# A change to a kernel

A Trainium2 kernel in raw Bass. Each change is traced through the code before it is run; then its result is given, and at the end why.

## The inputs

From the reference program:

~~~python
D_MODEL = 1024
BATCH = 1
SEQ = 256
DEPTH = 1
GDN_HEADS = 8
GDN_HEAD_DIM = 128
GDN_WIDTH = GDN_HEADS * GDN_HEAD_DIM
SSD_HEADS = 16
SSD_HEAD_DIM = 64
SSD_WIDTH = SSD_HEADS * SSD_HEAD_DIM
SSD_GROUPS = 2
SSD_STATE = 128
BC_WIDTH = SSD_GROUPS * SSD_STATE
MIX_WIDTH = GDN_WIDTH + SSD_WIDTH
CONV_K = 7
CHUNK = 64
N_EXPERTS = 16
EXPERT_FF = 512
EC_FACTOR = 2
EPS = 1e-6
DT_MIN = 1e-3
DT_MAX = 0.1
CONV_CH = 3 * GDN_WIDTH + SSD_WIDTH + 2 * BC_WIDTH
GATE_CH = GDN_WIDTH + SSD_WIDTH
SCALAR_CH = 4 * GDN_HEADS + 2 * SSD_HEADS
PROJ_OUT = CONV_CH + GATE_CH + SCALAR_CH
F32 = jnp.float32
DEPTH_2 = 2
BLOCK = 128
NEG = -1e30
MLA_HEADS = 8
MLA_Q_RANK = 256
MLA_KV_RANK = 128
MLA_NOPE = 64
MLA_ROPE = 32
MLA_V = 64
MLA_WIDTH = MLA_HEADS * MLA_V
ROPE_THETA = 10000.0
SWA_HEADS = 8
SWA_KV_HEADS = 2
SWA_GROUP = SWA_HEADS // SWA_KV_HEADS
SWA_HEAD_DIM = 64
SWA_WINDOW = 128
SWA_WIDTH = SWA_HEADS * SWA_HEAD_DIM
SWA_KV_WIDTH = SWA_KV_HEADS * SWA_HEAD_DIM
N_BRANCH = 3
def setup_inputs(seed=0):
    out = dict(first_inputs(seed))
    for name, value in second_inputs(seed + 1).items():
        if name != "x":
            out[name + "_2"] = value
    return out
def setup_inputs(seed=0):
    import zlib
    import numpy as np
    out = dict(_drawn_inputs(seed))
    spreads = {}
    factors = {'conv_b': 3.408,
     'gdn_norm_w': 4.728,
     'ssd_D': 5.606,
     'ssd_norm_w': 3.967,
     'norm2_w': 3.921,
     'b_ada_2': 2.773,
     'g_q_2': 8.0,
     'g_kv_2': 3.103,
     'sink_2': 28.578,
     'lam_k1_2': 8.0,
     'lam_k2_2': 19.842,
     'lam_q2_2': 2.817,
     'g_sub_2': 3.165}
    for name, (base, spread) in spreads.items():
        noise = np.random.default_rng([zlib.crc32(name.encode()), seed]).standard_normal(out[name].shape)
        drawn = base * np.exp(spread * noise) if base else spread * noise
        out[name] = __import__('jax').numpy.asarray(drawn.astype(out[name].dtype))
    for name, factor in factors.items():
        out[name] = (out[name] * factor).astype(out[name].dtype)
    return out
~~~

## The kernel

This version passes the check below. Parts that the changes do not touch are left out, as marked.

~~~python
import math
from contextlib import ExitStack
import concourse.bass as bass
from concourse import mybir
import numpy as np
P = 128
F32 = mybir.dt.float32
F32R = mybir.dt.float32r
ALU = mybir.AluOpType
ACT = mybir.ActivationFunctionType
AX_X = mybir.AxisListType.X
EPS = 1e-6
T = 256
TT = T // P
D = 1024
DK = D // P
GH, GD = 8, 128
SH, SP_ = 16, 64
SG = 2
# ... lines 20 to 30 left out
NE, CAP, FF = 16, 32, 512
EG = P // CAP
L2 = 2
HM, NOPE, ROPE, VM = 8, 64, 32, 64
QK_M = NOPE + ROPE
HS, KVS, DS = 8, 2, 64
HD, DD = 4, 64
# ... lines 38 to 43 left out
BIAS_W = 3 * P
# ... lines 45 to 64 left out
MODS = 3 * DK
V_GSUB = V_BADA + L2 * MODS
V_C = V_GSUB + L2
class Steps:
    def __init__(self, sem, names):
        self.sem, self.names, self.n = sem, names.split(), 0
    def at(self, name, r=0):
        return r * len(self.names) + self.names.index(name) + 1
    def one(self, name):
        due = self.names[self.n % len(self.names)]
        assert due == name, (due, name)
        self.n += 1
        return 1
# ... lines 78 to 146 left out
def hybrid_kernel(nc, A, out, scratch):
# ... lines 148 to 154 left out
    with ctx:
        def sem(name):
            return ctx.enter_context(nc.semaphore(name))
# ... lines 158 to 163 left out
        bank = [ctx.enter_context(nc.psum_tensor(f"bank{i}", [P, 512], F32)) for i in range(8)]
# ... lines 165 to 172 left out
        xres = sb("xres", TT, D)
# ... lines 174 to 176 left out
        small = sb("small", 64)
# ... lines 178 to 184 left out
        with ExitStack() as st:
# ... lines 186 to 219 left out
            xn = w_hi[0][:].rearrange("p (t d) -> p t d", t=TT)
# ... lines 221 to 254 left out
        bias = sb("bias", HS + HD, BIAS_W, where=post)
# ... lines 256 to 259 left out
        with ExitStack() as st:
# ... lines 261 to 263 left out
            hid = sb("hid", 2, FF, where=st)
            hidT = sb("hidT", 2, FF, where=st)
            routes = sb("routes", 4 * T + TT * NE + 8, where=st)
            f_norm = routes[:, 0:D]
# ... lines 268 to 290 left out
        with ExitStack() as st:
            y = sb("y", TT, D, where=st)
            xn3 = y
# ... lines 294 to 310 left out
            gs = sb("gs", TT, D, where=st)
# ... lines 312 to 344 left out
        def parts(block):
            name, i, k0, nk, c0, n = block
# ... lines 347 to 355 left out
        hi_done, lo_done = Steps(sem("hi_done"), "piece"), Steps(sem("lo_done"), "piece")
# ... lines 357 to 377 left out
        front_pe = Steps(sem("front_pe"), "cols x0 x1 x2 x3 scal cs rows")
        front_act = Steps(sem("front_act"), "rms n0 n1 n2 n3 n4 n5 n6 n7 beta lnd eg ed")
        front_dve = Steps(sem("front_dve"), "cols xn0 xn1 g gc halves rows done")
        masks_in = sem("masks_in")
        margins, front_sz, front_sl = sem("margins"), sem("front_sz"), sem("front_sl")
        conv_pe = Steps(sem("conv_pe"), "pair")
# ... lines 384 to 391 left out
        norm_sq = Steps(sem("norm_sq"), "pair")
        norm_pe = Steps(sem("norm_pe"), "pair")
        norm_act = Steps(sem("norm_act"), "pair")
        norm_dve = Steps(sem("norm_dve"), "pair")
        nat_pe = Steps(sem("nat_pe"), "bank")
        nat_out = Steps(sem("nat_out"), "bank")
        NAT = [(vnat, VT0, t, q) for t in range(TT) for q in range(2)] \
# ... lines 399 to 425 left out
        mix_gdn, mix_ssd = Steps(sem("mix_gdn"), "pair"), Steps(sem("mix_ssd"), "mixed")
# ... lines 427 to 448 left out
        rt_dve = Steps(sem("rt_dve"), "same n3 sums max aff mask sel0 sel1 selw")
        rt_pe = Steps(sem("rt_pe"), "x0 x1 x2 x3 sums logits affT posn")
        rt_pool = Steps(sem("rt_pool"), "lo0 lo1")
        gat_pe = Steps(sem("gat_pe"), "k")
# ... lines 453 to 465 stand in the diff
        ln_pe = Steps(sem("ln_pe"), "x0 x1 x2 x3")
        xs_dve, os_dve = Steps(sem("xs_dve"), "x0 x1 x2 x3 y0 y1 y2 y3"), Steps(sem("os_dve"), "bank")
        pj_pe, pj_act = Steps(sem("pj_pe"), "job"), Steps(sem("pj_act"), "job")
        mp_act = Steps(sem("mp_act"), "rms c0 c1")
# ... lines 470 to 482 left out
        w2_dve = Steps(sem("w2_dve"), "x0 x1")
# ... lines 484 to 524 left out
        def _(sp):
            sp.dma_start(xres[:], A["x"][0].rearrange("(t p) d -> p t d", p=P)).then_inc(load_x, 16)
            sp.dma_start(eye[:], A["tri"][:, 0, :]).then_inc(load_eye, 16)
            for i, (name, at, lo, n) in enumerate(ROW_LOADS):
                sp.dma_start(rows[at % P:at % P + n, at // P, :], A[name + "_rows"][lo:lo + n, :]).then_inc(load_rows, 16)
            sp.dma_start(wscal[:], A["w_in"][0].rearrange("(k p) n -> p k n", p=P)[:, :, PROJ - SCAL:PROJ]
                         ).then_inc(load_small, 16)
            for dst, name in ((brow, "dtb"), (arow, "alog"), (drow, "ssd_D")):
                lo = 0
                for part in (A[name] if isinstance(A[name], list) else [A[name]]):
                    n = part.shape[-1]
                    sp.dma_start(dst[:, lo:lo + n], part.to_broadcast([P, n])).then_inc(load_small, 16)
                    lo += n
            for n, (name, _, _, nk, _, w) in enumerate(plan):
                if slot[n] in slot[:n]:
                    sp.wait_ge(*block_free(max(m for m in range(n) if slot[m] == slot[n])))
                if n == n1:
                    sp.wait_ge(mix_ssd.sem, 1)
                if n >= n1 and slot[n] in (RING - 1, IN_MIXED) and slot[n] not in slot[n1:n]:
                    sp.wait_ge(out_pe.sem, 4)
                if n >= n1 and slot[n] == IN_GATES and slot[n] not in slot[n1:n]:
                    sp.wait_ge(mixT_pe.sem, 8)
                if slot[n] == IN_TOKENS:
                    sp.wait_ge(rt_pe.sem, rt_pe.at("sums"))
                if n == n2 + 3:
                    sp.wait_ge(table_out, 16)
                    for q in range(P // COPIES):
                        falling = bass.AP(tensor=tables.tensor, offset=P - 1 - q * COPIES,
                                          ap=[[(HS + HD) * 2 * T - 1, COPIES], [2 * T, HS + HD], [1, BIAS_W]])
                        sp.dma_start(bias[q * COPIES:(q + 1) * COPIES], falling).then_inc(bias_in, 16)
                for i, src in enumerate(parts(plan[n])):
# ... lines 556 to 561 left out
                    sp.dma_start(dst, src).then_inc(landed[slot[n]], 16)
                if n == 0:
                    sp.dma_start(tri[:], A["tri"]).then_inc(load_tri, 16)
                if n == 1:
                    for i in range(2):
                        sp.dma_start(w_r[:, :, i * NE:(i + 1) * NE], A["w_router"][0].rearrange("(k p) e -> p k e", p=P)
                                     ).then_inc(load_router, 16)
                    for src, at, n_rows in LATE_ROW_LOADS:
# ... lines 570 to 576 stand in the diff
                sp.dma_start(out[0, t * P:(t + 1) * P, half * COLW:(half + 1) * COLW], xres[:, t, half * COLW:(half + 1) * COLW]
                             ).then_inc(stored, 16)
            sp.wait_ge(stored, 4 * 16)
        @block.tensor
        def _(pe):
            taken = [0]
            def take(name):
# ... lines 584 to 586 left out
                assert got == name, (got, name)
# ... lines 588 to 593 left out
            def block_read():
                pending.append((used, 1))
            def part_read():
                pending.append((hi_read, 1))
            part = [0]
            def take_split(name):
                n = taken[0]
# ... lines 601 to 610 stand in the diff
                if pending:
                    ins.then_inc(*pending.pop(0))
                return ins
            def mm(o, lhsT, rhs, start=True, stop=True):
                return release(nc.tensor.matmul(o, lhsT, rhs, start=start, stop=stop))
# ... lines 616 to 640 left out
            def conv_tiles(pair, w, j):
                b = pair % 4
                if pair >= 4:
                    pe.wait_ge(conv_in.sem, 2 * (pair - 4) + 2)
# ... lines 645 to 648 left out
                last.then_inc(conv_pe.sem, conv_pe.one("pair"))
# ... lines 650 to 722 left out
            def nat_bank(i):
                dst, t0, t, q = NAT[i]
# ... lines 725 to 752 left out
            pe.wait_ge(front_dve.sem, front_dve.at("done"))
# ... lines 754 to 848 left out
                    last.then_inc(p_.sem, p_.one("S"))
# ... lines 850 to 852 left out
                    pe.wait_ge(a_.sem, a_.at("S", r))
# ... lines 854 to 1027 left out
            combined = [(i, g) for g in range(NE // EG - 1) for i in range(3)] + [(3, g) for g in range(NE // EG - 1)]
            def combine(i, g):
                t, half = i // 2, i % 2
                return mm(cmb_bank[i][:], selwT[:, g, t * P:(t + 1) * P], ysb[g][:, half * 512:(half + 1) * 512],
                          g == 0, g == NE // EG - 1)
            def combine_next():
                if combined[0] == (0, 0):
                    pe.wait_ge(pre_dve.sem, pre_dve.at("f1"))
                if combined[0] == (0, NE // EG - 2):
                    pe.wait_ge(ex_dve.sem, ex_dve.at("y0", NE // EG - 2))
                    pe.wait_ge(ex_act.sem, ex_act.at("y1", NE // EG - 2))
                combine(*combined.pop(0))
            for gi in range(NE // EG):
                if gi:
                    pe.wait_ge(ex_dve.sem, ex_dve.at("h", gi - 1))
                for pair in range(2):
                    for i_block, (name, k0) in enumerate(pair_order(gi * EG + 2 * pair)):
                        o = ("w_gate", "w_up").index(name)
                        w = take(name)
                        for k in range(DK // 2):
                            if gi == pair == 0 and i_block in (0, 2):
                                pe.wait_ge(gat_act.sem, k0 + k + 1)
                            for i in range(2):
                                j = 2 * pair + i
                                e = gi * EG + j
                                last = mm(bank[o][j * CAP:(j + 1) * CAP, :], xsT[:, k0 + k, e * CAP:(e + 1) * CAP],
                                          w[i][:, k, :], k0 + k == 0, k0 + k == DK - 1)
                        block_read()
                        if gi == pair == 0 and i_block == 1:
                            gather(4)
                        if gi == NE // EG - 1:
                            combine_next()
                        if pair and k0:
                            last.then_inc(ex_pe.sem, ex_pe.one(("gate", "up")[o]))
                    if gi == 0 and pair == 0:
# ... lines 1063 to 1068 stand in the diff
                last.then_inc(ex_pe.sem, ex_pe.one("hT"))
                pe.wait_ge(ex_act.sem, ex_act.at("hT", gi))
                if gi:
                    pe.wait_ge(ex_dve.sem, ex_dve.at("y0", gi - 1))
                    pe.wait_ge(ex_act.sem, ex_act.at("y1", gi - 1))
                for pair in range(2):
                    for k0 in range(0, FF // P, 2):
                        w = take("w_down")
                        for half in range(2):
                            for k in range(2):
                                for i in range(2):
                                    j = 2 * pair + i
                                    at = (k0 + k) * P + j * CAP
                                    last = mm(bank[4 + half][j * CAP:(j + 1) * CAP, :], hidT[:, gi % 2, at:at + CAP],
                                              w[i][:, k, half * 512:(half + 1) * 512], k0 + k == 0, k0 + k == FF // P - 1)
# ... lines 1084 to 1094 stand in the diff
                return [v[index] for v in pair]
            every = slice(None)
            def job_bank(ahead=0):
                n = pj_pe.n + ahead
                _, j = branch_of(n)
# ... lines 1100 to 1102 left out
            def channel_job(w, n, o):
                for i in range(n // P):
                    for k in range(DK):
                        last = mm3(o[:, i * T:(i + 1) * T], at(w, every, k, slice(i * P, (i + 1) * P)), at(xs, every, k),
                                   k == 0, k == DK - 1)
                last.then_inc(pj_pe.sem, pj_pe.one("job"))
            def gate_sums(w, t, c, o):
                for k in range(DK):
                    last = mm3(o[:, c * T:(c + 1) * T], at(xs, every, k, slice(t * P, (t + 1) * P)), at(w, every, k),
# ... lines 1112 to 1115 left out
            def gate_early(c, t):
                if (c, t) == (0, 0):
                    take_split("w_in_2")
                if t == 0:
                    early[c] = next_part()
# ... lines 1121 to 1123 left out
            def normed_transposes(l, t):
                pe.wait_ge(ln_dve.sem, ln_dve.at(f"xn{t}", l))
                for i in range(2):
                    for j in range(4):
                        k = 4 * i + j
                        last = tr(q4(bank[2 * t + i], j), xn3[:, t, k * P:(k + 1) * P])
                    last.then_inc(ln_pe.sem, ln_pe.one(f"x{2 * t + i}"))
            def first_jobs(l, t, sections):
                pe.wait_ge(xs_dve.sem, xs_dve.at(f"x{2 * t}", l))
                if l:
                    pe.wait_ge(w2_dve.sem, w2_dve.at(f"x{t}", l - 1))
                for ws, (kind, lo, n, _, _) in zip(sections, proj_jobs(0)[t]):
                    o = job_bank()
                    if t == 0:
                        m = take_split("w_in_2")
                    else:
# ... lines 1140 to 1149 stand in the diff
                            part_read()
                        elif ws is sections[1] and c == 0:
                            normed_transposes(l, 1)
                    last.then_inc(pj_pe.sem, pj_pe.one("job"))
            for l in range(L2):
# ... lines 1155 to 1159 left out
                for b in range(3):
# ... lines 1161 to 1164 left out
                    for section in proj_jobs(b)[1:] if b else []:
                        m = take_split("w_in_2")
                        if section[0][0] == "T" and m > 1:
                            for _, _, n, _, _ in section:
                                o = job_bank()
                                channel_job(next_part(), n, o)
# ... lines 1171 to 1233 left out
                            last.then_inc(tq_pe.sem, tq_pe.one("bank"))
# ... lines 1235 to 1307 left out
                        last.then_inc(ot_pe.sem, ot_pe.one("bank"))
# ... lines 1309 to 1325 left out
                        last.then_inc(ot_pe.sem, ot_pe.one("bank"))
# ... lines 1327 to 1331 left out
                    ws = []
# ... lines 1333 to 1352 left out
                        last.then_inc(yt_pe.sem, yt_pe.one("bank"))
                pe.wait_ge(gt_act.sem, groups_end(3 * l + 2))
                ws = []
# ... lines 1356 to 1372 left out
        def _(act):
            n_chain = [0]
            def link(ins):
                n_chain[0] += 1
                ins.then_inc(act_chain, 1)
                act.wait_ge(act_chain, n_chain[0])
            def f(o, i, fn, scale=1.0, bias=0.0, **kw):
                return nc.scalar.activation(o, i, fn, scale=scale, bias=bias, **kw)
            def warm(fn):
                f(small[:, 20:21], one32[:], fn)
            def rms(ssq, r, n):
                return f(r, ssq, ACT.Sqrt, scale=1.0 / n, bias=EPS)
# ... lines 1385 to 1387 left out
            rms(small[:, 0:2], small[:, 2:4], D).then_inc(front_act.sem, front_act.one("rms"))
# ... lines 1389 to 1427 left out
            for n in range(CT):
# ... lines 1429 to 1436 left out
                f(acc[:, i, :], raw[:, i, 0:T], ACT.Identity, scale=cols[:, V_CW + n:V_CW + n + 1],
                  bias=cols[:, V_CB + n:V_CB + n + 1]).then_inc(conv_tap0.sem, 1)
                if n in conv_mine(True):
                    if conv_mine(True).index(n):
                        act.wait_ge(conv_pool.sem, conv_mine(True).index(n))
# ... lines 1442 to 1458 left out
            def nat_copy(i):
                dst, t0, t, q = NAT[i]
# ... lines 1461 to 1465 left out
                f(o, v, ACT.Copy).then_inc(nat_out.sem, 1)
            gate_tile_out(0, 0)
            act.wait_ge(front_dve.sem, front_dve.at("done"))
            for h in range(GH):
# ... lines 1470 to 1472 left out
                for c in range(TT):
                    for d in range(2):
                        i = 2 * c + d
                        last = f(E[h % 4][:, i, :], bank[DECAY[h % 4]][:, i * P:(i + 1) * P], ACT.Exp,
                                 bias=nbias[:, c, d * GH + h:d * GH + h + 1])
# ... lines 1478 to 1493 left out
            def delta_squares(r):
                for s in range(2):
                    h = 2 * r + s
                    act.wait_ge(gdn_dve[s].sem, gdn_dve[s].at("o", r))
                    for t in range(TT):
                        last = f(cT[:, h, t * P:(t + 1) * P], onat[:, t, h * GD:(h + 1) * GD], ACT.Square,
                                 accum_out=small[:, 8 + t * GH + h:9 + t * GH + h])
                return last
            for r in range(GH // 2):
# ... lines 1503 to 1507 left out
                def rows_out(n):
                    act.wait_ge(ada_pe.sem, ada_pe.at("rows", n))
                    f(ntmp[:, n % 2, :], bank[6][:], ACT.Copy).then_inc(ada_act.sem, ada_act.one("rows"))
# ... lines 1511 to 1514 left out
                for s, h, p_, d_, a_, o_ in each():
                    act.wait_ge(p_.sem, p_.at("X5", r))
                    f(X[s], bank[1 + 3 * s][:].rearrange("p (i n) -> p i n", i=4), ACT.Copy).then_inc(a_.sem, a_.one("X5"))
                rows_out(n2_)
                for s, h, p_, d_, a_, o_ in each():
                    act.wait_ge(p_.sem, p_.at("Y6", r))
                    f(Y[s], bank[2 + 3 * s][:].rearrange("p (i n) -> p i n", i=4), ACT.Copy).then_inc(a_.sem, a_.one("Y6"))
# ... lines 1522 to 1526 left out
                    act.wait_ge(p_.sem, p_.at("S", r))
                    f(LT[:, h, 2:4, :], bank[3 * s][:, 0:2 * P].rearrange("p (i n) -> p i n", i=2), ACT.Copy
                      ).then_inc(a_.sem, a_.one("S"))
                for s, h, p_, d_, a_, o_ in each():
                    act.wait_ge(p_.sem, p_.at("Q2", r))
                    for i, (c, d) in enumerate(((1, 0), (0, 1))):
                        last = f(QS[s][:, c, :], bank[6 + s][:, i * P:(i + 1) * P], ACT.Copy,
                                 scale=eg[:, c, d * GH + h:d * GH + h + 1])
# ... lines 1535 to 1545 left out
            def state_copy(v):
                act.wait_ge(ssds_pe.sem, ssds_pe.at("h", v))
                f(hst[v % 2], bank[3][:], ACT.Copy).then_inc(ssds_act.sem, 1)
            ssd_exps(0)
            act.wait_ge(ssdh_pe.sem, 1)
            f(cbs.rearrange("p g n -> p (g n)"), bank[0][:], ACT.Copy).then_inc(ssdh_act.sem, ssdh_act.one("cb"))
# ... lines 1552 to 1555 left out
            def mix_copy(i):
# ... lines 1557 to 1560 left out
                if i < 4:
                    last = f(mixT_hi[0][:, 2 * i:2 * i + 2, :], b[:].rearrange("p (a n) -> p a n", a=2), ACT.Copy,
                             scale=cols[:, V_GDN:V_GDN + 1])
# ... lines 1564 to 1568 left out
            def out_high(q):
# ... lines 1570 to 1572 left out
                f(hi, raw_, ACT.Copy).then_inc(wo_hi.sem, wo_hi.one("piece"))
# ... lines 1574 to 1581 left out
            def state_squares(gi):
                act.wait_ge(mix_gated, gi + 1)
                n = MIX // 2 // SG
                for c in range(TT):
                    last = f(sq_out[:, c, gi * n:(gi + 1) * n], ynat[:, c, gi * n:(gi + 1) * n], ACT.Square,
                             accum_out=small[:, 24 + c * SG + gi:25 + c * SG + gi])
# ... lines 1588 to 1598 left out
            def token_squares(q):
                half, t = q // 2, q % 2
                act.wait_ge(out_dve.sem, q + 1)
                return f(xn2[:, t, half * COLW:(half + 1) * COLW], xres[:, t, half * COLW:(half + 1) * COLW], ACT.Square,
                         scale=1.0 / math.sqrt(D), accum_out=small[:, q:q + 1])
# ... lines 1604 to 1617 left out
            def high_part(t):
                f(xn2[:, t, :], xres[:, t, :], ACT.Copy, scale=small[:, 6 + t:7 + t])
                f(xn2_hi[:, t, :], xres[:, t, :], ACT.Copy, scale=small[:, 6 + t:7 + t]).then_inc(rt_act.sem, rt_act.one(f"hi{t}"))
            act.wait_ge(rt_dve.sem, rt_dve.at("max"))
            for t in range(TT):
                last = f(aff[:, t, :], aff[:, t, :], ACT.Exp, scale=small[:, 6 + t:7 + t], accum_out=stat[:, 2 + t:3 + t])
# ... lines 1624 to 1626 left out
            for k in range(DK):
                act.wait_ge(gat_pe.sem, k + 1)
                f(xsT[:, k, :], bank[4 + k % 4][:], ACT.Copy, scale=n2_rows[:, k:k + 1]).then_inc(gat_act.sem, 1)
            act.wait_ge(pre_dve.sem, pre_dve.at("lam"))
            f(lsum[:], lsum[:], ACT.Exp).then_inc(pre_act.sem, pre_act.one("lam"))
            for gi in range(NE // EG):
                act.wait_ge(ex_pe.sem, ex_pe.at("gate", gi))
                if gi >= 2:
                    act.wait_ge(ex_pe.sem, ex_pe.at("hT", gi - 2))
                f(hid[:, gi % 2, :], bank[0][:], ACT.Silu).then_inc(ex_act.sem, ex_act.one("silu"))
                act.wait_ge(ex_pe.sem, ex_pe.at("hT", gi))
                f(hidT[:, gi % 2, :], bank[2][:], ACT.Copy).then_inc(ex_act.sem, ex_act.one("hT"))
# ... lines 1639 to 1648 stand in the diff
                for dst, lo, hi, fn, s in job[4]:
# ... lines 1650 to 1661 stand in the diff
                    act.wait_ge(ln_pe.sem, ln_pe.at(f"x{2 * t + i}", l))
                    for j in range(4):
                        k = 4 * i + j
                        last = f(xT[:, k, t * P:(t + 1) * P], bank[2 * t + i][:, j * P:(j + 1) * P], ACT.Identity,
                                 scale=s_col[:, l, k:k + 1], bias=modc[:, l * MODS + k:l * MODS + k + 1])
                    last.then_inc(ln_act.sem, ln_act.one(f"n{2 * t + i}"))
            def latent_squares(t):
                act.wait_ge(pj_act.sem, pj_act.n)
# ... lines 1670 to 1681 stand in the diff
                    n_b = 3 * l + b
                    if n_b >= 2:
                        act.wait_ge(to_dve.sem, to_dve.at("o", 2 * (n_b - 2) + 1))
                    if b == 0:
# ... lines 1686 to 1691 left out
                        rms(stat3[:, 0:2], stat3[:, 4:6], RQ)
                        rms(stat3[:, 2:4], stat3[:, 6:8], RKV).then_inc(mp_act.sem, mp_act.one("rms"))
# ... lines 1694 to 1702 left out
                    if b == 0:
# ... lines 1704 to 1716 left out
                        for i in range(8):
                            act.wait_ge(tq_pe.sem, 8 * l + i + 1)
                            dst = qmT if i < 4 else kmT
                            f(dst[0:QK_M, 2 * (i % 4):2 * (i % 4) + 2, :], bank[i % 2][0:QK_M, :].rearrange("p (a n) -> p a n", a=2),
                              ACT.Copy).then_inc(tq_act.sem, tq_act.one("bank"))
                        if n_b:
                            act.wait_ge(bo_dve.sem, 4 * n_b)
                        for t in range(TT):
                            act.wait_ge(gt_pe.sem, groups(n_b) + t + 1)
                            f(gs[:, t, 0:512], bank[2 + t][:], ACT.Tanh, scale=0.5).then_inc(gt_act.sem, gt_act.one("group"))
                    def token_extras(t):
# ... lines 1728 to 1731 left out
                        elif b == 2:
                            act.wait_ge(un_V.sem, 8 * n_b + 4 * t + 4)
                            act.wait_ge(ot_pe.sem, 2 * n_b)
                            for h in range(HD):
                                link(f(oa[:, t, h * P:(h + 1) * P], bank[4 + t][:, h * P:(h + 1) * P], ACT.Square,
                                       accum_out=rr[:, t, h:h + 1]))
                            rms(rr[:, t, 0:HD], rr[:, t, 0:HD], 2 * DD).then_inc(to_act.sem, to_act.one("t"))
                    def heads_out(i):
# ... lines 1740 to 1744 left out
                        f(o, bank[4 + i][:].rearrange("p (a n) -> p a n", a=o.shape[1]), ACT.Copy,
                          scale=g_sub[:, l:l + 1] if b == 2 else 1.0).then_inc(ot_act.sem, ot_act.one("bank"))
# ... lines 1747 to 1757 left out
                    for it in range(UNITS + 1):
                        if it < UNITS:
# ... lines 1760 to 1765 left out
                            for m in range(2):
                                src = bank[u % 2][:, m * T:(m + 1) * T] if b == 0 else prob[:, u % 2, m, :]
                                last = f(prob[:, u % 2, m, :], src, ACT.Exp, scale=SCALE_M if b == 0 else 1.0,
                                         bias=nmx[:, u % 2, m:m + 1], accum_out=ssum[:, t, 2 * i + m:2 * i + m + 1])
# ... lines 1770 to 1772 left out
                        if it >= 1:
# ... lines 1774 to 1778 left out
                            f(probT[:, u % 2, 0:w_], bank[2 + u % 2][:, 0:w_], ACT.Copy).then_inc(un_pT.sem, un_pT.one("unit"))
# ... lines 1780 to 1799 left out
                      ).then_inc(yt_act.sem, yt_act.one("bank"))
                warm(ACT.Sqrt)
                for t in range(TT):
# ... lines 1803 to 1810 left out
                    f(stat3[:, 12 + t:13 + t], stat3[:, c + 1:c + 2], ACT.Sqrt, scale=1.0 / D, bias=stat3[:, c:c + 1]
                      ).then_inc(w2_act.sem, w2_act.one(f"rms{t}"))
# ... lines 1813 to 1816 left out
        def _(dve):
            n_chain = [0]
            def link(ins):
                n_chain[0] += 1
                ins.then_inc(dve_chain, 1)
                dve.wait_ge(dve_chain, n_chain[0])
            def split_lo(h, most=99):
                for q in range(lo_done.n, min(2 * h + 2, 2 * len(parts_of), lo_done.n + most)):
                    raw_, lo, hi = piece(q)
                    dve.wait_ge(hi_done.sem, q + 1)
                    tt(lo, raw_, hi.bitcast(F32), ALU.subtract).then_inc(lo_done.sem, lo_done.one("piece"))
            def split(x, hi, lo, done, step):
                link(nc.vector.tensor_copy(hi, x))
                tt(lo, x, hi.bitcast(F32), ALU.subtract).then_inc(done.sem, done.one(step))
            def inverse(v):
                link(nc.vector.reciprocal(v, v))
            tt, ts, stt = nc.vector.tensor_tensor, nc.vector.tensor_scalar, nc.vector.scalar_tensor_tensor
            nc.vector.memset(raw[:], 0.0).then_inc(margins, 1)
            nc.vector.memset(one32[:], 1.0 / 32).then_inc(c_ready, 1)
            dve.wait_ge(front_act.sem, front_act.at("rms"))
# ... lines 1837 to 1841 left out
            for t in range(TT):
                ts(xn[:, t, :], xres[:, t, :], small[:, 2 + t:3 + t], None, ALU.mult
                   ).then_inc(front_dve.sem, front_dve.one(f"xn{t}"))
# ... lines 1845 to 1849 left out
            tt(sz[:, :, 0:NSC], scal[:, :, 2 * GH:SCAL], brow[:].unsqueeze(1).to_broadcast(both), ALU.add).then_inc(front_sz, 1)
# ... lines 1851 to 1866 left out
            def decay_factors():
# ... lines 1868 to 1878 left out
                ts(neg_eg[:], eg[:], -1.0, None, ALU.mult).then_inc(front_dve.sem, front_dve.one("done"))
# ... lines 1880 to 1960 left out
            for r in range(GH // 2):
# ... lines 1962 to 2001 left out
                for s, h, p_, d_, a_, o_ in each():
                    dve.wait_ge(p_.sem, p_.at("o", r))
                    dve.wait_ge(a_.sem, a_.at("Q2", r))
                    tt(onat[:, :, h * GD:(h + 1) * GD], bank[3 * s][:, 0:2 * P].rearrange("p (c n) -> p c n", c=TT),
                       QS[s][:], ALU.add).then_inc(d_.sem, d_.one("o"))
# ... lines 2007 to 2013 left out
            def ssd_sum(u):
                dve.wait_ge(ssd_exp.sem, u + 1)
                tt(EE[u % 2][:, 0], EE[u % 2][:, 0], EE[u % 2][:, 1], ALU.add).then_inc(ssd_sum_dve.sem, ssd_sum_dve.one("unit"))
            def delta_gates(i):
# ... lines 2018 to 2023 left out
                last.then_inc(mix_gdn.sem, mix_gdn.one("pair"))
# ... lines 2025 to 2036 left out
                last.then_inc(mixT_dve.sem, mixT_dve.one("bank"))
# ... lines 2038 to 2110 left out
            for q in range(4):
# ... lines 2112 to 2114 left out
                tt(v, v, out_bank[q][:], ALU.add).then_inc(out_dve.sem, out_dve.one("q"))
# ... lines 2116 to 2141 left out
            tt(seqs[0:NE, :], seqs[0:NE, :], work[0:NE, :], ALU.mult).then_inc(rt_dve.sem, rt_dve.one("mask"))
# ... lines 2143 to 2157 left out
            nc.vector.tensor_reduce(lsum[:].rearrange("p a l -> p (a l)"), lam[:, 0:2].rearrange("p a l n -> p (a l) n"),
                                    AX_X, ALU.add).then_inc(pre_dve.sem, pre_dve.one("lam"))
# ... lines 2160 to 2162 left out
            for l in range(L2):
                ts(nlam[:, l:l + 1], nlam[:, l:l + 1], -LAM_INIT[l], None, ALU.add)
                ts(g_sub[:, l:l + 1], cols[:, V_GSUB + l:V_GSUB + l + 1], 1.0 - LAM_INIT[l], None, ALU.mult)
                gate = modc[:, l * MODS + 2 * DK:(l + 1) * MODS]
                tt(gate, gate, cols[:, V_GPOST + l * DK:V_GPOST + (l + 1) * DK], ALU.mult)
                last = stt(out=s_col[:, l], in0=modc[:, l * MODS + DK:l * MODS + 2 * DK], scalar=1.0,
                           in1=cols[:, V_GPRE + l * DK:V_GPRE + (l + 1) * DK], op0=ALU.add, op1=ALU.mult)
# ... lines 2170 to 2174 left out
            for gi in range(NE // EG):
                dve.wait_ge(ex_pe.sem, ex_pe.at("up", gi))
                dve.wait_ge(ex_act.sem, ex_act.at("silu", gi))
                v = hid[:, gi % 2, :]
                tt(v, v, bank[1][:], ALU.mult).then_inc(ex_dve.sem, ex_dve.one("h"))
                if gi == 2:
                    for i, name in enumerate(("g0", "g1", "g2", "g3", "f0", "f1")):
                        l, half = i // 2, i % 2
                        dve.wait_ge(pre_pe.sem, pre_pe.at(name))
                        v = (g_post[:, l] if l < L2 else f_norm)[:, half * 512:(half + 1) * 512]
# ... lines 2185 to 2207 stand in the diff
                    c = [v.unsqueeze(2).to_broadcast(shape) for v in c]
                n = 256 if len(shape) == 4 else 32
                w = [tmp[:, i // 2, (i % 2) * 256:(i % 2) * 256 + n] for i in range(4)]
                w = [v.rearrange("p (t h n) -> p t h n", t=TT, n=16) if len(shape) == 4 else v.rearrange("p (t n) -> p t n", t=TT)
                     for v in w]
                tt(w[0], x1, c[0], ALU.mult)
                tt(w[1], x2, c[1], ALU.mult)
                tt(w[2], x2, c[0], ALU.mult)
                link(tt(w[3], x1, c[1], ALU.mult))
                tt(o1, w[0], w[1], ALU.subtract)
                link(tt(o2, w[2], w[3], ALU.add))
# ... lines 2219 to 2238 stand in the diff
                for b in range(3):
                    n_b = 3 * l + b
                    if b == 0:
                        split_lo(read + 4)
                        dve.wait_ge(mp_act.sem, mp_act.at("rms", l))
                        inverse(stat3[:, 4:8])
                        rotate(cqkv[:, :, 384:400], cqkv[:, :, 400:416], [P, TT, 16], krt[:, :, 0:16], krt[:, :, 16:32])
                        for t in range(TT):
                            for i, (lo, n) in enumerate(((0, RQ), (RQ, RKV))):
                                last = ts(cqkv[:, t, lo:lo + n], cqkv[:, t, lo:lo + n], stat3[:, 4 + 2 * i + t:5 + 2 * i + t], None,
# ... lines 2249 to 2251 left out
                        split_lo(read + 1)
# ... lines 2253 to 2256 left out
                        x1, x2 = qv[:, :, :, NOPE:NOPE + 16], qv[:, :, :, NOPE + 16:QK_M]
                        rotate(x1, x2, [P, TT, HM, 16], x1, x2)
# ... lines 2259 to 2303 left out
                    def token_out(t):
# ... lines 2305 to 2316 left out
                        else:
# ... lines 2318 to 2320 left out
                            nc.vector.reciprocal(rr[:, t, :], ssum[:, t, :]).then_inc(to_dve.sem, to_dve.one("ss"))
# ... lines 2322 to 2350 left out
                        ins.then_inc(os_dve.sem, os_dve.one("bank"))
# ... lines 2352 to 2391 left out
                for t in range(TT):
                    for half in range(2):
                        dve.wait_ge(w2_act.sem, w2_act.at(("half", "rms")[half] + str(t), l))
# ... lines 2395 to 2398 left out
                    for half in range(2):
                        cols_ = slice(half * 512, (half + 1) * 512)
# ... lines 2401 to 2404 left out
                        elif half:
                            last.then_inc(w2_dve.sem, w2_dve.one(f"x{t}"))
# ... lines 2407 to 2418 left out
            def link(ins):
                n_chain[0] += 1
                ins.then_inc(pool_chain, 1)
                pool.wait_ge(pool_chain, n_chain[0])
# ... lines 2423 to 2568 left out
~~~

## The check

Each version is built for the chip and then run in the instruction-level simulator with its race detector on. The run must end, and the outputs must be finite and agree with the reference within bounds. A version can fail by a data race, a semaphore race, a deadlock, NaN or inf, wrong values, a read of memory that it has not written, or a refusal by the build. The simulator fills memory that was never written with NaN and refuses most reads of bytes that still belong to an earlier tile.

## Change 1, to the kernel above

~~~diff
--- before.py
+++ after.py
@@ -453,13 +453,13 @@
         gat_act = Steps(sem("gat_act"), "k")
         sw_pe = Steps(sem("sw_pe"), "bank")
         sw_dve = Steps(sem("sw_dve"), "bank")
-        cmb_bank = [bank[i] for i in (6, 3, 7, 0)]
+        cmb_bank = [bank[i] for i in (6, 3, 7, 2)]
         ex_pe = Steps(sem("ex_pe"), "gate up hT y0 y1")
         ex_act = Steps(sem("ex_act"), "silu hT y1")
         ex_dve = Steps(sem("ex_dve"), "h y0")
         cmb_pe = Steps(sem("cmb_pe"), "q")
-        cmb_dve = Steps(sem("cmb_dve"), "h0 h1 done0 done1")
-        cmb_act = Steps(sem("cmb_act"), "t0 t1")
+        cmb_dve = Steps(sem("cmb_dve"), "x00 y00 x01 y01 x10 e0 x11 y10 y11 e1 root")
+        cmb_act = Steps(sem("cmb_act"), "mean0 mean1 root")
         ln_act = Steps(sem("ln_act"), "n0 n1 n2 n3")
         ln_rms = Steps(sem("ln_rms"), "t0 t1")
         ln_dve = Steps(sem("ln_dve"), "xn0 xn1")
@@ -570,7 +570,7 @@
                         sp.dma_start(rows[at - V_GPOST:at - V_GPOST + n_rows, 4, :], src).then_inc(load_late_rows, 16)
                     sp.dma_start(slots[:], A["slots"]).then_inc(load_router, 16)
                     sp.dma_start(n2_rows[:], A["norm2_w"][0].rearrange("(p k) -> p k", p=P)).then_inc(load_router, 16)
-            sp.wait_ge(cmb_dve.sem, cmb_dve.at("done1"))
+            sp.wait_ge(cmb_dve.sem, cmb_dve.at("root"))
             for i in range(4):
                 t, half = i // 2, i % 2
                 sp.wait_ge(x_done, i + 1)
@@ -601,10 +601,10 @@
                 taken[0] += 1
                 assert plan[n][0] == name and parts_of[part[0]][:2] == (n, 0), (plan[n], name)
                 return parts_of[part[0]][2]
-            def next_part():
+            def next_part(pieces=2):
                 h = part[0]
                 part[0] += 1
-                pe.wait_ge(lo_done.sem, 2 * h + 2)
+                pe.wait_ge(lo_done.sem, 2 * h + pieces)
                 _, lo, hi = part_views(h)
                 return [hi, lo]
             def release(ins):
@@ -1063,6 +1063,8 @@
                         select_weights()
                 if gi == 2:
                     norm_rows()
+                if gi == NE // EG - 1:
+                    combine_next()
                 pe.wait_ge(ex_dve.sem, ex_dve.at("h", gi))
                 for j in range(4):
                     last = tr(q4(bank[2], j), hid[:, gi % 2, j::FF // P])
@@ -1084,11 +1086,11 @@
                             if pair and k0:
                                 last.then_inc(ex_pe.sem, ex_pe.one(f"y{half}"))
                         block_read()
-                        if gi == NE // EG - 1:
+                        if gi == NE // EG - 1 and (len(combined) > 1 or pair and k0):
                             combine_next()
-            pe.wait_ge(ex_dve.sem, ex_dve.at("y0", 3))
-            pe.wait_ge(ex_act.sem, ex_act.at("y1", 3))
+            assert not combined
             for i in range(4):
+                pe.wait_ge(*((ex_dve.sem, ex_dve.at("y0", 3)) if i % 2 == 0 else (ex_act.sem, ex_act.at("y1", 3))))
                 combine(i, NE // EG - 1).then_inc(cmb_pe.sem, 1)
             xs, os_ = [xT_hi[:], xT_r[:]], [oT_hi[:], oT_r[:]]
             def at(pair, *index):
@@ -1140,10 +1142,12 @@
                         m = len(ws)
                     for c in range(m):
                         if t == 0:
-                            ws.append(next_part())
+                            ws.append(next_part(1 if part[0] == 0 else 2))
                         for k in range(DK):
                             if ws is sections[0] and c == 0 and k == DK // 2:
                                 pe.wait_ge(xs_dve.sem, xs_dve.at(f"x{2 * t + 1}", l))
+                                if l == t == 0:
+                                    pe.wait_ge(lo_done.sem, 2)
                             last = mm3(o[:, c * n // m:(c + 1) * n // m], at(xs, every, k, slice(t * P, (t + 1) * P)), at(ws[c], every, k),
                                        k == 0, k == DK - 1)
                         if t:
@@ -1639,10 +1643,16 @@
                 act.wait_ge(ex_pe.sem, ex_pe.at("y1", gi))
                 f(ysb[gi][:, 512:1024], bank[5][:], ACT.Copy).then_inc(ex_act.sem, ex_act.one("y1"))
             warm(ACT.Sqrt)
-            def combine_squares(t):
-                act.wait_ge(cmb_dve.sem, cmb_dve.at(f"h{t}"))
-                link(f(hid[:].rearrange("p a n -> p (a n)"), xres[:, t, :], ACT.Square, accum_out=small[:, 8 + t:9 + t]))
-                rms(small[:, 8 + t:9 + t], small[:, 10 + t:11 + t], D).then_inc(cmb_act.sem, cmb_act.one(f"t{t}"))
+            def combine_square(name, t, half):
+                act.wait_ge(cmb_dve.sem, cmb_dve.at(f"{name}{t}{half}"))
+                c = 8 + 4 * t + 2 * "xy".index(name) + half
+                return f((hid, hidT)["xy".index(name)][:, half, :], (xres, gs)["xy".index(name)][:, t, half * 512:(half + 1) * 512], ACT.Square,
+                         scale=1.0 / math.sqrt(D), accum_out=small[:, c:c + 1])
+            def combine_root(t):
+                link(combine_square("y", t, 1))
+                act.wait_ge(cmb_dve.sem, cmb_dve.at(f"e{t}"))
+                f(small[:, 2 + t:3 + t], small[:, 11 + 4 * t:12 + 4 * t], ACT.Sqrt, bias=small[:, 18 + t:19 + t]
+                  ).then_inc(ln_rms.sem, ln_rms.one(f"t{t}"))
             def do_job(job):
                 act.wait_ge(pj_pe.sem, pj_act.n + 1)
                 o = bank_of(pj_act.n)
@@ -1650,12 +1660,8 @@
                     last = f(dst, o[:, lo:hi], fn, scale=s)
                 last.then_inc(pj_act.sem, pj_act.one("job"))
             def ln_squares(l, t):
-                if l == 0:
-                    act.wait_ge(cmb_dve.sem, cmb_dve.at(f"done{t}"))
-                else:
-                    act.wait_ge(w2_dve.sem, w2_dve.at(f"x{t}", l - 1))
-                link(f(hid[:].rearrange("p a n -> p (a n)") if l == t == 0 else xn3[:, t, :], xres[:, t, :], ACT.Square,
-                       accum_out=small[:, t:t + 1]))
+                act.wait_ge(w2_dve.sem, w2_dve.at(f"x{t}", l - 1))
+                link(f(xn3[:, t, :], xres[:, t, :], ACT.Square, accum_out=small[:, t:t + 1]))
                 rms(small[:, t:t + 1], small[:, 2 + t:3 + t], D).then_inc(ln_rms.sem, ln_rms.one(f"t{t}"))
             def ln_copies(l, t):
                 for i in range(2):
@@ -1670,12 +1676,20 @@
                 for i, (lo, n) in enumerate(((0, RQ), (RQ, RKV))):
                     last = f(tmp[:, 0, 0:n], cqkv[:, t, lo:lo + n], ACT.Square, accum_out=stat3[:, 2 * i + t:2 * i + t + 1])
                     link(last)
-            combine_squares(0)
-            ln_squares(0, 0)
-            combine_squares(1)
+            combine_square("x", 0, 0)
+            combine_square("y", 0, 0)
+            combine_square("x", 0, 1).then_inc(cmb_act.sem, cmb_act.one("mean0"))
+            combine_root(0)
+            combine_square("x", 1, 0)
+            combine_square("x", 1, 1)
             ln_copies(0, 0)
-            ln_squares(0, 1)
+            combine_square("y", 1, 0).then_inc(cmb_act.sem, cmb_act.one("mean1"))
+            combine_root(1)
+            f(small[:, 4:6], small[:, 16:18], ACT.Sqrt).then_inc(cmb_act.sem, cmb_act.one("root"))
             warm(ACT.Silu)
+            act.wait_ge(cmb_dve.sem, cmb_dve.at("root"))
+            for t in range(TT):
+                f(xres[:, t, :], gs[:, t, :], ACT.Copy, scale=small[:, 4 + t:5 + t])
             ln_copies(0, 1)
             for l in range(L2):
                 for b in range(3):
@@ -2185,23 +2199,27 @@
                         nc.vector.tensor_copy(v, bank[7 if i % 2 == 0 else 3][:]).then_inc(pre_dve.sem, pre_dve.one(name))
                 dve.wait_ge(ex_pe.sem, ex_pe.at("y0", gi))
                 nc.vector.tensor_copy(ysb[gi][:, 0:512], bank[4][:]).then_inc(ex_dve.sem, ex_dve.one("y0"))
-            def combine(i):
-                t, half = i // 2, i % 2
+            def combine(t, half):
+                i, cols_ = 2 * t + half, slice(half * 512, (half + 1) * 512)
                 dve.wait_ge(cmb_pe.sem, i + 1)
-                v = xres[:, t, half * 512:(half + 1) * 512]
-                last = tt(v, v, cmb_bank[i][:], ALU.add)
-                if half:
-                    last.then_inc(cmb_dve.sem, cmb_dve.one(f"h{t}"))
-            def final_norm(t):
-                dve.wait_ge(cmb_act.sem, cmb_act.at(f"t{t}"))
-                inverse(small[:, 10 + t:11 + t])
-                stt(out=xres[:, t, :], in0=xres[:, t, :], scalar=small[:, 10 + t:11 + t], in1=f_norm, op0=ALU.mult,
-                    op1=ALU.mult).then_inc(cmb_dve.sem, cmb_dve.one(f"done{t}"))
-            for i in range(4):
-                combine(i)
+                tt(xres[:, t, cols_], xres[:, t, cols_], cmb_bank[i][:], ALU.add).then_inc(cmb_dve.sem, cmb_dve.one(f"x{t}{half}"))
+            def weighted(t, half):
+                cols_ = slice(half * 512, (half + 1) * 512)
+                dve.wait_ge(cmb_dve.sem, cmb_dve.at(f"x{t}{half}"))
+                tt(gs[:, t, cols_], xres[:, t, cols_], f_norm[:, cols_], ALU.mult).then_inc(cmb_dve.sem, cmb_dve.one(f"y{t}{half}"))
+            def mean_term(t):
+                dve.wait_ge(cmb_act.sem, cmb_act.at(f"mean{t}"))
+                x0, x1, y0 = (small[:, 8 + 4 * t + i:9 + 4 * t + i] for i in range(3))
+                mean, term = (small[:, i + t:i + t + 1] for i in (16, 18))
+                link(stt(out=mean, in0=x0, scalar=EPS, in1=x1, op0=ALU.add, op1=ALU.add))
+                stt(out=term, in0=mean, scalar=EPS, in1=y0, op0=ALU.mult, op1=ALU.add).then_inc(cmb_dve.sem, cmb_dve.one(f"e{t}"))
             dve.wait_ge(pre_dve.sem, pre_dve.at("f1"))
-            final_norm(0)
-            split_lo(0, 1)
+            combine(0, 0)
+            weighted(0, 0)
+            combine(0, 1)
+            weighted(0, 1)
+            combine(1, 0)
+            mean_term(0)
             def rotate(x1, x2, shape, o1, o2):
                 c = [rot[:, :, i * 16:(i + 1) * 16] for i in range(2)]
                 if len(shape) == 4:
@@ -2219,20 +2237,28 @@
             def normed_tokens(l, t):
                 dve.wait_ge(ln_rms.sem, ln_rms.at(f"t{t}", l))
                 inverse(small[:, 2 + t:3 + t])
-                ts(xn3[:, t, :], xres[:, t, :], small[:, 2 + t:3 + t], None, ALU.mult).then_inc(ln_dve.sem, ln_dve.one(f"xn{t}"))
-            def split_tokens(l, t):
-                for i in range(2):
+                ts(xn3[:, t, :], (xres if l else gs)[:, t, :], small[:, 2 + t:3 + t], None, ALU.mult
+                   ).then_inc(ln_dve.sem, ln_dve.one(f"xn{t}"))
+            def split_tokens(l, t, banks=(0, 1)):
+                for i in banks:
                     dve.wait_ge(ln_act.sem, ln_act.at(f"n{2 * t + i}", l))
                     k, n = slice(4 * i, 4 * i + 4), slice(t * P, (t + 1) * P)
                     split(xT[:, k, n], xT_hi[:, k, n], xT_r[:, k, n], xs_dve, f"x{2 * t + i}")
             read = 0
             normed_tokens(0, 0)
+            combine(1, 1)
+            split_lo(0, 1)
+            split_tokens(0, 0, (0,))
             split_lo(0)
-            split_tokens(0, 0)
+            split_tokens(0, 0, (1,))
             split_lo(read + 1)
-            final_norm(1)
+            weighted(1, 0)
+            weighted(1, 1)
             split_lo(read + 2)
+            mean_term(1)
             normed_tokens(0, 1)
+            dve.wait_ge(cmb_act.sem, cmb_act.at("root"))
+            nc.vector.reciprocal(small[:, 4:6], small[:, 4:6]).then_inc(cmb_dve.sem, cmb_dve.one("root"))
             split_lo(read + 3)
             split_tokens(0, 1)
             for l in range(L2):
~~~

### Trace

1. Hunks in order.
 - `cmb_bank` last entry goes from bank 0 to bank 2. `cmb_dve` has eleven steps, `cmb_act` three.
 - SP waits for `root` instead of `done1`.
 - `next_part(pieces=2)` waits for `2 * h + pieces`.
 - One `combine_next()` is added before the transposes of group 3, and the calls in the w_down loop become conditional.
 - The last combines wait per half, on `y0` or `y1`.
 - `first_jobs` takes its first part after one piece and waits for `lo_done` 2 at k = 4.
 - ACT gets `combine_square` and `combine_root`, touching `hid`, `hidT`, small columns 2-5 and 8-19. `ln_squares` loses its l = 0 arm. ACT also writes xres from gs.
 - DVE gets `combine(t, half)`, `weighted`, `mean_term`, a `normed_tokens` that reads gs, and a `split_tokens` with chosen banks.

2. Count of `combine_next`. `combined` has 3·3 + 3 = 12 entries. Group 3 makes 8 calls in the gate/up blocks (two pairs, four blocks each), and the new call is the ninth. Entries 1-9 are i = 0, 1, 2 for g = 0, 1, 2, in banks 6, 3, 7. Three entries (3, g) remain. In w_down, block 1 has length 3, so it calls; block 2 has length 2, so it calls; block 3 has length 1 with k0 = 0, so it skips; block 4 has pair 1 and k0 = 2, so it calls. `assert not combined` holds.

3. Does bank 2 collide with the transposes of hid? PE writes bank 2 with `tr(q4(bank[2], j), ...)`, and ACT reads it in `f(hidT[...], bank[2][:], ...)`. PE then meets `pe.wait_ge(ex_act.sem, ex_act.at("hT", gi))` before w_down. The first (3, 0) follows that wait with start=True, and the ninth call still targets bank 7. Nothing else printed writes bank 2 until `normed_transposes(0, 1)`, which waits for xn1. xn1 follows ln_rms t1, then e1, then x11, the read of bank 2. This is ordered on both sides.

4. Does skipping a call lose a release? `block_read` leaves a pending increment, which the next `mm` consumes. After block 3 that is the first matmul of block 4, which carries no other increment. Groups 0 to 2 release the same way between blocks, since they have no combine there; the released count is unchanged.

5. Last combines. i = 0 and 2 read `ysb[3][:, 0:512]`, written by DVE with y0. i = 1 and 3 read columns 512-1023, written by ACT with y1. The waits alternate y0, y1, y0, y1 to match.

6. Order of `cmb_dve` increments against its names. DVE issues x00, y00, x01, y01, x10, e0, then `normed_tokens(0, 0)`, then x11, the splits, y10, y11, e1, `normed_tokens(0, 1)`, root. This equals the string, so every `one` assertion holds. All increments come from DVE, in order, so no wait can be met by a different engine's increment. `cmb_act` issues mean0, mean1, root, also equal.

7. Deadlock. ACT passes x00, y00, x01 at counts 1, 2, 3, gives mean0, passes y01 at 4, then needs e0 at 6. DVE reaches e0 with `cmb_pe` 3 and mean0. ACT then gives ln_rms t0 and DVE gives xn0 and x11. ACT takes x10 and x11, then `ln_copies(0, 0)` needs PE transposes that need only xn0. DVE's x0 split needs n0; its x1 split needs n1. Next come y10 and y11. ACT gives mean1 after y10. `split_lo(2)` stands before e1 as it stood before `normed_tokens(0, 1)` earlier; its hi producer is not printed. e1, ln_rms t1 and xn1 follow. ACT issues root before waiting for DVE's root, and DVE's root waits only for ACT's root. No printed cycle exists.

8. First weight part. PE waits for `lo_done` 1, runs k = 0..3, then at k = 4 waits for x1 and `lo_done` 2. This is right if a piece is half of the k range; `piece` is left out, so that stays open. Since lo of a piece waits for its hi, one count covers both halves of the split.

9. Arithmetic. With scale 1/sqrt(1024) the accumulators of the two halves sum to means. Columns for t = 0 are x 8, 9 and y 10, 11; for t = 1 they are 12-15. `mean` is x0 + EPS + x1 = r², and `term` is EPS·r² + y0. ACT takes sqrt(y1 + term). The old result was x·f/r divided by sqrt(mean((x·f)²)/r² + EPS), which equals y / sqrt(mean(y²) + EPS·r²). xres becomes y / r through column 4 + t. Values agree. Column 20, used by `warm`, is not touched.

10. Visibility of the scalars. mean0 rides on x01, issued after x00 and y00 on ACT's strict FIFO, so columns 8-10 are written. Column 11 is linked before the Sqrt. `mean` is linked before `term`. ACT's root reads columns 16 and 17 after e0 and e1. The reciprocal of 4:6 signals `root` before ACT uses it as scale. The Trainium skill's VectorE page warns that its drain does not protect a same-engine read; here `weighted` waits for its own x step, and `normed_tokens` reads gs behind y01 or y11 by way of ln_rms.

11. Scratch. `hid` and `hidT` may still feed PE when ACT writes squares. ACT already waited for `hT` 3 and `y1` 3, and y1 rides on the last w_down matmul. The repeated use of hid and hidT halves for t = 1 comes after the link in `combine_root(0)`. No problem here.

12. Late write of xres by ACT. DVE's readers of xres end at y11, for which ACT waited; ACT's own squares of xres come before the `link` in `combine_root(1)`. The later Tanh writes gs on ACT too, after the copies and behind the wait on `pj_act` in `latent_squares`. The w2 readers stand behind `w2_act`, which ACT issues later. SP's `root` wait alone would not cover the copies, but each store also waits for `x_done`, whose producer is left out.

13. Aliasing. y and gs belong to the ExitStack after the one that holds hid, hidT and routes, so their bytes may overlap. gs is now written after `cmb_pe` 1 and y[:, 0] after `cmb_pe` 3, while PE may still read `ysb[3]`; f_norm in routes stays live until y11; hidT is written until y11, after xT and its splits for t = 0. Whether gs meets ysb or f_norm, or hidT meets xT or its splits, depends on lines 261-263, 294-310 and others left out. No printed line shows an overlap. If y starts over a buffer such as xsT, the gather's result is dead by then.

14. Operand rules. `tt` on xres takes one PSUM input. The Sqrt bias is a [P, 1] column. The `stt` scalars are immediates. All are legal.

15. Weighing. Counts, step names, banks, sums and waits all close. The riskiest new access is the early `weighted(0, 0)` write into gs, whose placement is not printed; its own ordering with later readers closes through `y00`, `y01` and `ln_rms`. The forecast is a pass, with a data race through overlapping bytes as the main alternative.

Verdict before the run: it passes the check (chance of passing: 68 in 100).

### Result

The version passed the check. It also gave the right result on a Trainium2 chip.

## Why change 1 passed

A near version failed with a data race:

~~~text
PsumBankConflict: PSUM bank conflict (core 0): PE WRITE(bank0) and the earlier DVE READ(bank0) both use PSUM bank 0, partitions 0-31, and nothing orders them: the earlier instruction is DVE instruction #489 and engine PE is only synchronized with DVE instructions through #488.
Prior Instruction I-9556 : DVE TensorTensor wait:S[cmb_pe]>=4 out=[dt.float32@xres_set+1536:[[2048, 128], [1, 512]]] in=[dt.float32@xres_set+1536:[[2048, 128], [1, 512]], dt.float32@bank0_set:[[512, 128], [1, 512]]] op=AluOpType.add  update:S[cmb_dve]++1
[cut]
~~~

From that version to this one:

~~~diff
--- before.py
+++ after.py
@@ -454,5 +454,5 @@
         sw_pe = Steps(sem("sw_pe"), "bank")
         sw_dve = Steps(sem("sw_dve"), "bank")
-        cmb_bank = [bank[i] for i in (6, 3, 7, 0)]
+        cmb_bank = [bank[i] for i in (6, 3, 7, 2)]
         ex_pe = Steps(sem("ex_pe"), "gate up hT y0 y1")
         ex_act = Steps(sem("ex_act"), "silu hT y1")
@@ -1070,6 +1070,4 @@
                     last = tr(q4(bank[2], j), hid[:, gi % 2, j::FF // P])
                 last.then_inc(ex_pe.sem, ex_pe.one("hT"))
-                if gi == NE // EG - 1:
-                    combine_next()
                 pe.wait_ge(ex_act.sem, ex_act.at("hT", gi))
                 if gi:
~~~

The place most easily broken is the bank of the fourth combine. DVE now issues `normed_tokens(0, 0)` before `combine(1, 1)`, so `xn0` no longer tells PE that all four combines have been read. PE's `normed_transposes(0, 0)` waits only for `xn0` and writes `bank[2 * t + i]`, banks 0 and 1.

The near version kept bank 0 for the fourth combine. Its message names DVE's add that waits for `cmb_pe` 4, works on `xres_set+1536` (t = 1, half = 1) and reads bank 0. PE was synchronized through #488 only, likely the `xn0` multiply; that add is #489. The PE write is likely a transpose of `normed_transposes(0, 0)`.

Here `cmb_bank` ends in bank 2. Its next printed transposes are in `normed_transposes(0, 1)`, behind `xn1`, which DVE issues after `x11`. `first_jobs(0, 0)` also waits for `x0` of `xs_dve`, issued after `x11`. Bank 2 held the group 3 transposes of `hid`, so the near version's `combine_next()` between them and the `hT` wait had to go; otherwise (3, 0) would write before ACT's copy (not run).

Before the change, `final_norm(0)` stood after all four combines. The rule, that two engines on one bank and quadrant need an order, comes from the message and the PSUM skill page.

The trace in hindsight. The forecast was right. Step 3 decided it: it puts (3, 0) after the `hT` wait and bank 2's reuse after `xn1`, and so after `x11`. The recount agrees: 12 entries, nine before the transposes, then w_down blocks 1, 2 and 4. Step 15 ranked the early `gs` write as riskiest, while the near version broke at bank 0, which no step examined; step 3 had closed only its replacement, bank 2. Step 8 left the size of a piece open, step 12 left the producer of `x_done` unseen, and step 13 left the placement of `gs`, `y` and `hidT` unseen. The simulator's pass leaves no race found there in that run; the right result on the chip is reported separately.

To carry over. When a consumer's last read is moved behind the signal that frees the next phase, check that read's PSUM bank against the banks the next phase writes on that signal, and check the replacement bank's earlier users too.
